# A change to a kernel

A Trainium2 kernel in raw Bass. Each change is traced through the code before it is run; then its result is given, and at the end why.

## The inputs

From the reference program:

~~~python
D_MODEL = 1024
BATCH = 1
SEQ = 256
DEPTH = 1
EPS = 1e-6
CHUNK = 128
SSD_INNER = D_MODEL
SSD_HEADDIM = 64
SSD_HEADS = SSD_INNER // SSD_HEADDIM
SSD_GROUPS = 2
SSD_STATE = 128
SSD_CONV = 4
SSD_CONV_DIM = SSD_INNER + 2 * SSD_GROUPS * SSD_STATE
LRU_WIDTH = D_MODEL
LRU_BLOCKS = 4
LRU_BLOCK = LRU_WIDTH // LRU_BLOCKS
LRU_CONV = 4
LRU_C = 8.0
RET_HEADS = 4
RET_QK_DIM = D_MODEL // (2 * RET_HEADS)
RET_V_DIM = D_MODEL // RET_HEADS
RET_WIDTH = RET_HEADS * RET_V_DIM
ROPE_BASE = 10000.0
FFN_DIM = 3 * D_MODEL
FFN_CONV = 3
N_BRANCHES = 3
IN_SPLITS = (SSD_INNER, SSD_CONV_DIM, SSD_HEADS, LRU_WIDTH, LRU_WIDTH,
             RET_HEADS * RET_QK_DIM, RET_HEADS * RET_QK_DIM, RET_WIDTH, RET_WIDTH,
             N_BRANCHES * D_MODEL)
IN_PROJ_DIM = sum(IN_SPLITS)
DEPTH_2 = 2
CTX_LEN = 256
GRID_W = 64
CONV_W = D_MODEL // 4
CONV_K = 31
MLSTM_DH = 64
MLSTM_W = D_MODEL // 4
MLSTM_HEADS = MLSTM_W // MLSTM_DH
MLSTM_CHUNK = 64
DIFF_DH = 64
Q_BLOCK = 128
def setup_inputs(seed=0):
    out = dict(first_inputs(seed))
    for name, value in second_inputs(seed + 1).items():
        if name != "x":
            out[name + "_2"] = value
    return out
def setup_inputs(seed=0):
    import zlib
    import numpy as np
    out = dict(_drawn_inputs(seed))
    spreads = {}
    factors = {'ssd_conv_b': 3.247,
     'ssd_norm': 4.365,
     'lru_b_a': 8.0,
     'lru_b_i': 8.0,
     'norm_ffn': 3.254,
     'ffn_conv_b': 4.229,
     'norm1_g_2': 5.349,
     'norm2_g_2': 4.538,
     'conv_b_2': 7.593,
     'conv_ln_g_2': 8.0,
     'conv_ln_b_2': 8.0,
     'mlstm_norm_g_2': 8.0,
     'diff_norm_g_2': 7.104,
     'final_g_2': 2.966}
    for name, (base, spread) in spreads.items():
        noise = np.random.default_rng([zlib.crc32(name.encode()), seed]).standard_normal(out[name].shape)
        drawn = base * np.exp(spread * noise) if base else spread * noise
        out[name] = jnp.asarray(drawn.astype(out[name].dtype))
    for name, factor in factors.items():
        out[name] = (out[name] * factor).astype(out[name].dtype)
    return out
~~~

## The kernel

This version passes the check below. Parts that the changes do not touch are left out, as marked.

~~~python
import math
from contextlib import ExitStack
import numpy as np
import concourse.bass as bass
from concourse import mybir
F32 = mybir.dt.float32
F32R = mybir.dt.float32r
U32 = mybir.dt.uint32
ALU = mybir.AluOpType
ACT = mybir.ActivationFunctionType
AX = mybir.AxisListType
P = 128
D = 1024
KT = D // P
T = 256
# ... lines 16 to 24 left out
ML_H, ML_D = 4, 64
# ... lines 26 to 29 left out
def small_columns():
    cols = {}
    at = 0
    def add(name, n):
        nonlocal at
        cols[name] = (at, n)
        at += n
    for name, n in (("norm_mix", 8), ("ssd_conv_w", 48), ("ssd_conv_b", 12), ("ssd_norm", 8), ("ssd_d", 8),
                    ("lru_conv_w", 32), ("lru_conv_b", 8), ("lru_b_a", 8), ("lru_b_i", 8), ("lru_lambda", 8),
                    ("norm_ffn", 8), ("ffn_conv_w", 72), ("ffn_conv_b", 24), ("norm_final", 8), ("final_g", 8),
                    ("cond", 16), ("dt_bias", 1), ("a_log", 1)):
        add(name, n)
    for l in range(LAYERS):
        for name, n in (("ada_b", 48), ("norm1", 8), ("norm2", 8), ("conv_w", 2 * CONV_K), ("conv_b", 2),
                        ("ln_g", 2), ("ln_b", 2), ("gate_b", 1), ("ml_norm", 1), ("df_norm", 1)):
            add(f"{name}{l}", n)
    return cols, at
SMALL, N_SMALL = small_columns()
def const_columns():
    cols = {}
    at = 0
    for name, n in (("ident", P), ("iota", P), ("iota16", 16), ("gather", 24)):
        cols[name] = (at, n)
# ... lines 53 to 61 stand in the diff
N_TABLE = 3072 + RET_H * 384
def shape_tables():
# ... lines 64 to 70 stand in the diff
    i = np.arange(P)
    put(c, CONST, "ident", np.eye(P, dtype=f))
    put(c, CONST, "iota", np.tile(i.astype(f), (P, 1)))
    rot = np.zeros((P, P), f)
    rot[i[1::2], i[0::2]] = -1.0
    rot[i[0::2], i[1::2]] = 1.0
    put(m, MIX, "rot", rot)
    tri = (i[None, :] >= i[:, None]).astype(f)
# ... lines 79 to 88 stand in the diff
    sel = np.zeros((SSD_H, SSD_H, P), f)
    for h in range(SSD_H):
        sel[h, h] = 1.0
    put(t, TABLE, "sel", sel)
    inv = (f(1.0) / (f(10000.0) ** np.linspace(0.0, 1.0, 64, dtype=f))).astype(f)
    ang = (np.arange(T, dtype=f)[:, None] * inv[None]).astype(f).T
    cos, sin = np.repeat(np.cos(ang), 2, 0), np.repeat(np.sin(ang), 2, 0)
    k_scale = f(P ** -0.5)
    put(t, TABLE, "ret_cos", cos)
    put(t, TABLE, "ret_sin", sin)
    put(t, TABLE, "retk_cos", cos * k_scale)
    put(t, TABLE, "retk_sin", sin * k_scale)
    gamma = np.log(1.0 - np.exp2(-5.0 - np.arange(RET_H)))
    s, l = i[:, None], np.arange(T)[None]
# ... lines 103 to 108 left out
    return {"consts": c, "mix_tables": m, "tables": t, "axial": rope.astype(f).reshape(P, 2 * T)}
# ... lines 110 to 117 left out
class Space:
    def __init__(self, tensor, size):
        self.tensor, self.size, self.at = tensor, size, 0
    def take(self, *shape):
        n = int(np.prod(shape))
        assert self.at + n <= self.size, (self.at, n, self.size)
        ap = self.tensor[:, self.at:self.at + n]
        self.at += n
        if len(shape) == 2:
            return ap.rearrange("p (a b) -> p a b", b=shape[1])
        if len(shape) == 3:
            return ap.rearrange("p (a b c) -> p a b c", b=shape[1], c=shape[2])
        return ap
def linker(eng, sem):
    n = [0]
    def link(ins):
        n[0] += 1
        ins.then_inc(sem, 1)
        eng.wait_ge(sem, n[0])
    return link
def build(nc, x, smalls, consts, mix_tables, tables, axial, w_in1, w_lru, w_br, w_o1, w_f1, w_f2, ada, w_in2,
          w_out2, w_q2, keys2, peer_u, peer_v, lam, out):
    ctx = ExitStack()
    with ctx:
        def sb(name, shape):
            return ctx.enter_context(nc.sbuf_tensor(name, shape, F32))
        def pair_of(name, shape):
            at = (nc.sbuf_base + 31) // 32 * 32
            return sb(name, shape), nc.alloc_sbuf_tensor_at(name + "_r", shape, F32R, offset=at)
# ... lines 147 to 158 left out
        arena_at = (nc.sbuf_base + 31) // 32 * 32
        arena = sb("arena", [P, n_arena])
        bank = [ctx.enter_context(nc.psum_tensor(f"bank{i}", [P, 512], F32)) for i in range(8)]
# ... lines 162 to 169 left out
        def mx(name):
            o, n = MIX[name]
            return MT[:, o - mix_at:o - mix_at + n]
# ... lines 173 to 210 left out
        def arrived(pe, n, it=None):
# ... lines 212 to 215 left out
        def product(pe, n, out_ap, rhs, it=None):
# ... lines 217 to 220 left out
        def high(act, n0, m, a_hi):
# ... lines 222 to 224 left out
            act.activation(ring_hi[:, m % NH, :], ring[:, (n0 + m) % NS, :], ACT.Copy).then_inc(a_hi, 1)
        def low(eng, n0, m, a_hi, lows, pre=0):
            slot = (n0 + m) % NS
            eng.wait_ge(a_hi, m + 1 - pre)
            eng.tensor_tensor(ring_lo[:, slot, :], ring[:, slot, :], ring_hi[:, m % NH, :].bitcast(F32),
                              ALU.subtract).then_inc(lows, 1)
# ... lines 231 to 256 left out
        A = Space(arena, n_arena)
        x_in = ctx.enter_context(nc.semaphore("x_in"))
        smalls_in = ctx.enter_context(nc.semaphore("smalls_in"))
        tables_in = ctx.enter_context(nc.semaphore("first_tables_in"))
# ... lines 261 to 271 left out
        def part_high(act, gain, kt, made):
            act.activation(h_hi(kt), xl(kt), ACT.Copy, scale=gain(kt)).then_inc(made, 1)
        def part_low(dve, gain, kt, highs, made):
            dve.wait_ge(highs, kt + 1)
            dve.scalar_tensor_tensor(h_lo(kt), xl(kt), gain(kt), h_hi(kt).bitcast(F32), ALU.mult,
                                     ALU.subtract).then_inc(made, 1)
# ... lines 278 to 284 left out
        MT, mix_at = A.take(512), 0
# ... lines 286 to 302 left out
        mixer_mark = A.at
# ... lines 304 to 325 left out
        kinds += [(ACT.Copy, q_ret, i) for i in range(4)] + [(ACT.Copy, k_ret, i) for i in range(4)]
        kinds += [(ACT.Copy, v_ret, i) for i in range(8)] + [(ACT.Silu, z_gate, i) for i in range(8)]
# ... lines 328 to 346 left out
        pieces += [(MT[:, :], mix_tables[:, 0:512])]
        gain = column("norm_mix")
        side_ready = [ctx.enter_context(nc.semaphore(f"side_ready{i}")) for i in range(NSIDE)]
        with Phase("x_hi", "x_lo", "first_lo", "squares", "sums", "a_root", "by_act", "by_dve", "scaled", "a_chain", "v_chain",
                   "dt_soft", "a_hi", "p_lo", "side_done", "v_pad", "a_cond", "kept", "turned", "v_mods", "v_dt", "a_xbc",
                   "small_t", "v_small", "xs_t", "v_xs", "cb_ps", "v_cb", "bc_ps", "v_seg", "a_exp",
                   "v_m", "y_ps", "v_y", "v_yz", "a_ysq", "ysum", "a_yroot",
                   "v_yn", "rot_ps", "v_rot", "rotated", "vt_ps", "a_vt", "sc_ps", "v_sc", "r_ps",
# ... lines 355 to 358 left out
                small_t, v_small, xs_t, v_xs, cb_ps, v_cb, bc_ps, v_seg, a_exp, v_m, y_ps,
                v_y, v_yz, a_ysq, ysum, a_yroot, v_yn, rot_ps, v_rot, rotated, vt_ps, a_vt,
                sc_ps, v_sc, r_ps, a_y, a_sq, norm_ps, v_inv, a_rroot, v_retn, a_sp, v_sp, gates_ps,
# ... lines 362 to 366 left out
            def _(sp):
# ... lines 368 to 375 left out
                for b in range(NB):
                    stream(sp, b + 1)
                    if 1 <= b <= len(pieces):
                        dst, src = pieces[b - 1]
                        sp.dma_start(dst, src).then_inc(tables_in, 16)
# ... lines 381 to 386 left out
                sp.wait_ge(tables_in, 16 * len(pieces))
            @block.tensor
            def _(pe):
# ... lines 390 to 414 left out
                def turn_small():
                    pe.wait_ge(tables_in, 16 * len(pieces))
# ... lines 417 to 435 left out
                def broadcast(h):
# ... lines 437 to 439 left out
                    pe.matmul(bank[4][:, 0:T], table("sel")[0:SSD_H, h * P:(h + 1) * P], acsT,
                              start=True, stop=True).then_inc(bc_ps, 1)
# ... lines 442 to 453 left out
                def rotate(n):
# ... lines 455 to 459 left out
                    pe.matmul(bank[4][:, 0:T], mx("rot"), qk[n][0], start=True, stop=True).then_inc(rot_ps, 1)
# ... lines 461 to 471 left out
                def scores(h):
# ... lines 473 to 478 left out
                    pe.matmul(bank[5][:, T:384], k_ret[:, h, P:T], q_ret[:, h, P:T], start=True, stop=True).then_inc(sc_ps, 1)
# ... lines 480 to 591 left out
            def _(dve):
# ... lines 593 to 607 left out
                def scale(b, rows=P):
                    dve.wait_ge(blocks_done, n0 + b + 1)
                    ps = bank[b % 3][0:rows, 0:T]
                    return dve.tensor_tensor(ps, ps, rs[0:rows], ALU.mult)
# ... lines 612 to 648 left out
                def mask(g):
                    dve.wait_ge(cb_ps, g + 1)
                    dve.tensor_tensor(cb[:, g, :], bank[5 + g][:, 0:384], mx("causal"), ALU.mult).then_inc(v_cb, 1)
                def segment(h):
                    dve.wait_ge(bc_ps, h + 1)
# ... lines 654 to 681 left out
                def decay(h):
                    dve.wait_ge(sc_ps, h + 1)
# ... lines 684 to 791 left out
            def _(act):
# ... lines 793 to 795 left out
                act.activation(eps[:, 6:7], ones[:, 0:1], ACT.Copy)
# ... lines 797 to 813 left out
                def extras(b):
# ... lines 815 to 831 left out
                    if 39 <= b < 43:
                        p = b - 39
                        act.wait_ge(vt_ps, p + 1)
                        act.activation(v_tok[:, :, 2 * p * P:2 * (p + 1) * P].rearrange("p t (e c) -> p e t c", e=2),
                                       bank[5 + p % 2][:, :].rearrange("p (e t c) -> p e t c", e=2, t=TT),
                                       ACT.Copy).then_inc(a_vt, 1)
# ... lines 838 to 840 left out
                    if 45 <= b < 49:
                        h = b - 45
                        act.wait_ge(r_ps, h + 1)
                        act.activation(y_ret[:, 2 * h:2 * h + 2, :],
                                       bank[6][:, :].rearrange("p (t c) -> p t c", t=2), ACT.Copy).then_inc(a_y, 1)
# ... lines 846 to 895 left out
        def residual(n, rhs, gain=None, streams=(1,), parts=None, norm=None):
# ... lines 897 to 899 left out
            mark = A.at
# ... lines 901 to 955 left out
            A.at = mark
        def output_both(mix, sq, rs, mod):
            n0 = used[0]
            steps = [(s, d) for s in range(2) for d in range(KT)]
            with Phase("by_dve", "c_sq", "c_sum", "c_root", "c_chain", "c_normed", "c_high", "first_hi", "first_lo",
# ... lines 961 to 989 left out
                def _(dve):
# ... lines 991 to 995 left out
                    for i, (s, d) in enumerate(steps):
# ... lines 997 to 1008 left out
                        if 11 <= i < 15:
                            for kt in (2 * i - 22, 2 * i - 21):
                                dve.wait_ge(c_high, kt + 1)
                                dve.scalar_tensor_tensor(H_r[:, kt, 0, :], H[:, kt, 0, :], mod[:, 24 + kt, 0:1],
                                                         H_r[:, kt, 1, :].bitcast(F32), ALU.add, ALU.subtract)
# ... lines 1014 to 1021 left out
        A.at = mixer_mark
# ... lines 1023 to 1027 left out
        XH = nc.alloc_sbuf_tensor_at("h_high", [P, 2, KT, T], F32R, offset=arena_at + 4 * 2 * T)
        A.at = 2 * T + 2 * KT * T
# ... lines 1030 to 1096 left out
        with Phase("lam_in", "by_dve", "v_chain", "v_lam", "a_lam", "v_scale", "a_scale", "c_sq", "c_sum", "c_root", "c_normed",
# ... lines 1098 to 1155 left out
            def _(dve):
# ... lines 1157 to 1172 left out
                for l in range(LAYERS):
                    nl = lambda_of(l)
                    link(dve.tensor_tensor(nl, lam2[:, l, 1:2], lam2[:, l, 0:1], ALU.subtract))
                    link(dve.tensor_scalar(nl, nl, -lambda_init(l), None, ALU.add))
                for d in range(KT):
# ... lines 1178 to 1186 left out
                    if 4 <= d < 6:
                        for kt in range(4 * d - 16, 4 * d - 12):
                            dve.wait_ge(c_high, kt + 1)
                            dve.scalar_tensor_tensor(h_hi(kt), H[:, kt, 0, :], MODS[:, 0, kt, 0:1],
                                                     XH[:, 0, kt, :].bitcast(F32), ALU.add, ALU.subtract)
                    if d == KT - 2:
                        for m in range(NH):
                            low(dve, n0 + 24, m, first_hi, first_lo)
        used[0] += 24
        for l in range(LAYERS):
            last = l == LAYERS - 1
            lam_init = lambda_init(l)
            streams = (1,) if last else (0, 1)
            t0 = T if last else 0
            A.at = 0
            mod = MODS[:, l, :, :]
            nlam = lambda_of(l)
            layer_mark = A.at
            A.at = layer_mark
# ... lines 1206 to 1211 stand in the diff
            acc, csq, crs, u_sig = mix[:, 0:2, :], mix[:, 2:4, :], mix[:, 4, :], mix[:, 5:7, :]
            tmp = mix[:, 7, :].rearrange("p (a b) -> p a b", a=2)
            u_pad = A.take(2, 2, T + CONV_K - 1)
            mq, mk, mo = (A.take(2, 2 * T) for _ in range(3))
            fresh = A.take(2, 2 * T)
            g_tmp = A.take(2 * T)
# ... lines 1218 to 1223 stand in the diff
            v_aug = A.take(4, ML_H, ML_D + 1)
            dv_tok = A.take(4, 4 * P)
            ax_t = A.take(2, T)
            E = A.take(2, 2, 2 * T)
            fg, Lt, on = (E.rearrange("p a b c -> p (a b c)")[0:rows, i * 2 * T:(i + 1) * 2 * T] for i in range(3))
            htmp = A.take(4, ML_D)
            stats = A.take(2, 8)
            rec = A.take(2, 4)
            ms = A.take(32)
            dg = A.take(1)
            wb = A.take(2, 4, 2 * T)
            pT = A.take(2, 2 * T)
            yd = A.take(4, 4 * P)
            hs = A.take(4, ML_H, ML_D)
# ... lines 1238 to 1244 left out
            def at(name, i):
# ... lines 1246 to 1248 left out
            def first_of(b):
                return t0 if names[b][0] in ("sig", "glu", "mo", "mq", "dq") else 0
# ... lines 1251 to 1254 left out
            tiles = list(range(t0 // P, 4))
# ... lines 1256 to 1280 left out
            def valued(s):
                return sum((h > 0 and k < 2) + (h == ML_H) for j, x in enumerate(head_slots) if x <= s for h, k in (divmod(j, 4),))
# ... lines 1283 to 1285 left out
            def spans(d, st):
                if d == 0:
                    r = [(max(st * P, t0), 2 * T)]
                elif st >= 2:
                    r = [(T, (st + 1) * P)]
                elif last:
                    r = [(T, 2 * T)]
                else:
                    r = [(0, 2 * T)] if st == 1 else [(0, P), (T, 2 * T)]
                return r
            def sources(d, tt):
                if d == 0:
                    return list(range(tt + 1))
                return list(range(tt, 2)) if tt < 2 else [0, 1] + list(range(tt, 4))
            n0 = used[0]
# ... lines 1301 to 1319 stand in the diff
                    pool.memset(Mx, 0.0)
                    pool.memset(on, 1.0).then_inc(padded, 1)
                    pool.memset(u_pad, 0.0).then_inc(padded, 1)
                    pool.memset(v_aug, 1.0).then_inc(padded, 1)
                    w = sm(f"conv_w{l}")
                    y = acc[:, 1, t0:].rearrange("p (s t) -> p s t", t=T)
                    part = g_tmp[:, t0:].rearrange("p (s t) -> p s t", t=T)
                    def tap(k):
                        src = u_pad[:, 1, streams[0]:, k:k + T]
                        if k == 0:
                            pool.wait_ge(by_dve, 3)
                            pool.tensor_scalar(y, src, w[:, 1:2], sm(f"conv_b{l}")[:, 1:2], ALU.mult, ALU.add).then_inc(p_tap, 1)
                        else:
                            if k > 1:
                                pool.wait_ge(p_tap, 2 * k - 1)
# ... lines 1335 to 1347 left out
                def _(pe):
                    def evacuated(b):
                        pe.wait_ge(by_act if evac[b] == "act" else by_dve, evac[:b + 1].count(evac[b]))
                    def turn_state():
                        pe.wait_ge(v_state, 1)
                        for tt in range(4):
                            pe.transpose(bank[4][:, tt * rows:(tt + 1) * rows], ig[:, tt * P:(tt + 1) * P],
                                         ident[0:rows, 0:rows])
                        pe.wait_ge(a_en, 1)
                        for tt in range(4):
                            mm = pe.transpose(bank[4][:, (4 + tt) * rows:(5 + tt) * rows], En[:, tt * P:(tt + 1) * P],
                                              ident[0:rows, 0:rows])
                        mm.then_inc(tok_ps, 1)
                    def turn_values(s):
                        b = at(*turn_at[s])
                        pe.wait_ge(by_act, act_of(b))
                        if turned_by(s) > 1:
                            pe.wait_ge(a_vt, turned_by(s) - 1)
                        if any(x < s for x in share_slots):
                            pe.wait_ge(a_pt, sum(x < s for x in share_slots))
                        for tt in range(4):
# ... lines 1369 to 1375 stand in the diff
                        for e, x in enumerate(qk(h)):
                            mm = pe.matmul(bank[5][:, e * T:(e + 1) * T], mx("rot"), x, start=True, stop=True)
                        mm.then_inc(rot_ps, 1)
                    def step(b, s, kt):
                        k = slice(kt * P, (kt + 1) * P)
                        o, hi, lo = bank[b][:, s * T:(s + 1) * T], ring_hi[:, b, k], ring_lo[:, (n0 + b) % NS, k]
                        pe.matmul(o, hi, XH[:, s, kt, :], start=(kt == 0), stop=False)
                        pe.matmul(o, hi, H_r[:, kt, s, :], start=False, stop=False)
                        return pe.matmul(o, lo, XH[:, s, kt, :], start=False, stop=(kt == KT - 1))
                    def half_block(b, half):
                        a = first_of(b)
                        o = bank[bank_of(b)][:, a:].rearrange("p (s t) -> p s t", t=T)
                        hi, lo = ring_hi[:, b % NH, :], ring_lo[:, (n0 + b) % NS, :]
                        for kt in range(4 * half, 4 * half + 4):
                            k = slice(kt * P, (kt + 1) * P)
                            pe.matmul(o, hi[:, k], XH[:, a // T:, kt, :], start=(kt == 0), stop=False)
                            pe.matmul(o, hi[:, k], H_r[:, kt, a // T:, :], start=False, stop=False)
                            mm = pe.matmul(o, lo[:, k], XH[:, a // T:, kt, :], start=False, stop=(kt == KT - 1))
                        if half:
                            mm.then_inc(blocks_done, 1)
                    def broadcast(h, d):
# ... lines 1397 to 1406 stand in the diff
                            pe.wait_ge(by_act, max(act_of(at("mk", h // 2)), act_of(at("mq", h // 2))))
                        if st < 2:
                            pe.wait_ge(v_z, 8 * h + 4 + 4 * st)
                        else:
                            pe.wait_ge(v_w, 8 * h + 2 * st - 2)
                        pe.matmul(bank[2 + st % 2][:, t0:], mk[r, h // 2, st * P:(st + 1) * P], mq[r, h // 2, t0:],
                                  start=True, stop=True).then_inc(sc_ps, 1)
                    def values(h, d, s):
                        pe.wait_ge(v_w, 8 * h + 8)
                        if h or d:
                            pe.wait_ge(v_h, 2 * h + d)
                        else:
                            pe.wait_ge(v_tok, 1)
                        if attended(s):
# ... lines 1421 to 1427 left out
                        mm.then_inc(pv_ps, 1)
                    def head(h, k, s):
                        if h and k < 2:
                            values(h - 1, k, s)
                        if h == ML_H:
# ... lines 1433 to 1456 left out
                    def attend(n):
# ... lines 1458 to 1462 left out
                        if valued(attend_slots[n]):
                            pe.wait_ge(v_h, valued(attend_slots[n]))
                        nk = keys_of(n) // P
                        for k in range(nk):
                            mm = pe.matmul(bank[4][:, 384:512], pT[:, n % 2, k * P:(k + 1) * P], dv_tok[:, k, h * P:(h + 1) * P],
                                           start=(k == 0), stop=(k == nk - 1))
                        mm.then_inc(o_ps, 1)
                    def mean_of(dst, x, sem, ready):
                        for i in range(2):
                            if ready is not None:
                                pe.wait_ge(ready, i + 1)
                            mm = pe.matmul(dst, ones[:, :], x[:, i, t0:], start=(i == 0), stop=(i == 1))
                        mm.then_inc(sem, 1)
                    def between(s):
                        if s == conv_at[0]:
# ... lines 1478 to 1480 left out
                            mean_of(bank[bank_of(nb - 2)][:, t0:], acc, mean_ps, None)
                        if s == conv_at[1]:
                            pe.wait_ge(v_cent, 2)
                            mean_of(bank[bank_of(nb - 2)][:, t0:], csq, var_ps, a_csq)
# ... lines 1485 to 1521 left out
                    pe.wait_ge(v_hn, 1)
                    for b in range(2):
# ... lines 1524 to 1526 left out
                        mm.then_inc(ht_ps, 1)
# ... lines 1528 to 1531 left out
                    mm.then_inc(ht_ps, 1)
                @block.scalar
                def _(act):
                    link = linker(act, a_chain)
                    def keep_values(s):
                        name, i = turn_at[s]
                        act.wait_ge(vt_ps, turned_by(s))
                        if name == "mv":
                            act.wait_ge(padded, 3)
                            act.activation(v_aug[:, :, 2 * i:2 * i + 2, 0:ML_D],
                                           bank[7][:, :].rearrange("p (t h e) -> p t h e", t=4, h=2), ACT.Copy).then_inc(a_vt, 1)
                        else:
                            act.activation(dv_tok[:, :, i * P:(i + 1) * P],
                                           bank[7][:, :].rearrange("p (t c) -> p t c", t=4), ACT.Copy).then_inc(a_vt, 1)
                    def evacuate(b):
# ... lines 1547 to 1556 left out
                        act.activation(dst, bank[bank_of(b)][:, a:], ACT.Sigmoid if name == "sig" else ACT.Copy,
                                       scale=ML_D ** -0.5 if name == "mk" else 1.0).then_inc(by_act, 1)
                    def decays(h, d):
                        for st in range(4):
                            act.wait_ge(v_z, 8 * h + 4 * d + st + 1)
                            for lo, hi in spans(d, st):
                                w = act.activation(wb[:, d, st, lo:hi], wb[:, d, st, lo:hi], ACT.Exp, scale=-1.0)
                            w.then_inc(a_w, 1)
# ... lines 1565 to 1573 left out
                    def keep_weights(n):
# ... lines 1575 to 1578 left out
                        act.activation(pT[:, n % 2, 0:nk], bank[7][:, 0:nk], ACT.Copy).then_inc(a_pt, 1)
# ... lines 1580 to 1586 left out
                    def between(s):
                        if s == conv_at[0] + 1:
                            for i in range(2):
                                act.wait_ge(v_cent, i + 1)
                                act.activation(csq[:, i, t0:], acc[:, i, t0:], ACT.Square, scale=T ** -0.5).then_inc(a_csq, 1)
                        if s == root_at:
                            act.wait_ge(var_ps, 1)
                            act.activation(crs[:, t0:], bank[bank_of(nb - 2)][:, t0:], ACT.Sqrt, bias=eps[:, 0:1]).then_inc(a_root, 1)
                            act.wait_ge(by_act, act_of(nb - 1))
                            act.activation(mo[:, :, t0:], mo[:, :, t0:], ACT.Sigmoid).then_inc(a_mo, 1)
                        if s in turn_at:
                            keep_values(s)
                        for h, k in heads_at(s):
                            if h < ML_H and k < 2:
# ... lines 1601 to 1607 left out
                        if s == root_at + 2:
                            act.wait_ge(v_mean, 1)
                            act.activation(ms[:, 4 * tiles[0]:16], ms[:, 4 * tiles[0]:16], ACT.Sqrt).then_inc(a_mean, 1)
# ... lines 1611 to 1613 left out
                    for kt in range(KT):
                        act.wait_ge(n_normed, kt + 1)
                        act.activation(XH[:, 1, kt, :], hl(kt), ACT.Identity, bias=mod[:, kt, 1:2]).then_inc(n_high, 1)
                    for b in range(nb):
                        if b >= NH:
                            between(2 * b)
                        if evac[b] == "act":
                            evacuate(b)
                        if b + NH < nb:
                            high(act, n0, b + NH, a_hi)
                        if b == 0:
                            act.wait_ge(by_dve, 1)
                            link(act.activation(Lt, fg, ACT.Abs))
                            link(act.activation(Lt, Lt, ACT.Exp, scale=-1.0))
# ... lines 1628 to 1633 stand in the diff
                    for s in range(2 * nb, slots):
                        between(s)
                    squares(N - 1)
                    act.wait_ge(v_dmean, 1)
                    act.activation(ms[:, 16 + 4 * tiles[0]:32], ms[:, 16 + 4 * tiles[0]:32], ACT.Sqrt).then_inc(a_dmean, 1)
                    for i in range(2):
                        act.wait_ge(v_norm, i + 1)
                        act.activation(mix[:, i, t0:], acc[:, i, t0:], ACT.Silu, bias=sm(f"ln_b{l}")[:, i:i + 1])
                    act.wait_ge(ht_ps, 3)
                    for h in range(2):
                        act.activation(mix[:, 4 + h, t0:], bank[4 + h][:, t0:], ACT.Copy, scale=dg)
                @block.vector
                def _(dve):
                    link = linker(dve, v_chain)
                    def part(kt):
                        dve.wait_ge(n_high, kt + 1)
                        dve.scalar_tensor_tensor(h_lo(kt), hl(kt), mod[:, kt, 1:2], XH[:, 1, kt, :].bitcast(F32),
                                                 ALU.add, ALU.subtract).then_inc(n_low, 1)
# ... lines 1652 to 1659 left out
                    gb = sm(f"gate_b{l}")
                    dve.wait_ge(blocks_done, n0 + 1)
                    dve.tensor_scalar(ig, bank[0][0:36, :], gb[0:36], None, ALU.add)
                    dve.tensor_scalar(fg, bank[0][64:100, :], gb[64:100], None, ALU.add).then_inc(by_dve, 1)
                    dve.wait_ge(a_soft, 1)
                    dve.wait_ge(padded, 1)
                    link(dve.scalar_tensor_tensor(Lt, fg, 0.0, Lt, ALU.min, ALU.subtract))
                    def scans(dst, op, data0, data1, initial):
                        f, r = slice(0, 4), slice(32, 36)
                        dve.tensor_tensor_scan(dst[f], data0[f], data1[f], initial, op[0], op[1])
                        link(dve.tensor_tensor_scan(dst[r, T - 1::-1], data0[r, T - 1::-1], data1[r, T - 1::-1],
                                                    initial, op[0], op[1]))
                        link(dve.tensor_tensor_scan(dst[r, 2 * T - 1:T - 1:-1], data0[r, 2 * T - 1:T - 1:-1],
                                                    data1[r, 2 * T - 1:T - 1:-1], dst[r, 0:1], op[0], op[1]))
# ... lines 1674 to 1680 stand in the diff
                        dve.wait_ge(by_act, act_of(at("sig", i)))
                        dve.wait_ge(blocks_done, n0 + glu + 1)
                        dve.tensor_tensor(u_pad[:, i, streams[0]:, CONV_K // 2:CONV_K // 2 + T],
                                          bank[bank_of(glu)][:, t0:].rearrange("p (s t) -> p s t", t=T),
                                          u_sig[:, i, t0:].rearrange("p (s t) -> p s t", t=T), ALU.mult).then_inc(by_dve, 1)
                    dve.wait_ge(by_dve, 3)
                    w = sm(f"conv_w{l}")
                    y = acc[:, 0, t0:].rearrange("p (s t) -> p s t", t=T)
                    def tap(k):
                        src = u_pad[:, 0, streams[0]:, k:k + T]
                        if k == 0:
                            dve.tensor_scalar(y, src, w[:, 0:1], sm(f"conv_b{l}")[:, 0:1], ALU.mult, ALU.add).then_inc(v_tap, 1)
                        else:
                            dve.wait_ge(v_tap, k)
                            dve.scalar_tensor_tensor(y, src, w[:, 2 * k:2 * k + 1], y, ALU.mult, ALU.add).then_inc(v_tap, 1)
                    def keep_tokens():
# ... lines 1697 to 1702 stand in the diff
                        for e, x in enumerate(qk(h)):
                            dve.tensor_tensor(tmp[:, e, :], bank[5][:, e * T:(e + 1) * T], ax_t[:, 1, :], ALU.mult).then_inc(v_rot, 1)
                            link(dve.tensor_tensor(x, x, ax_t[:, 0, :], ALU.mult))
                            dve.wait_ge(v_rot, 2 * h + e + 1)
                            r = dve.tensor_tensor(x, x, tmp[:, e, :], ALU.add)
                        r.then_inc(roped, 1)
                    def exponents(h, d):
                        c = 32 * d + h
                        dve.wait_ge(bc_ps, 2 * h + d + 1)
                        if h:
                            dve.wait_ge(pv_ps, 2 * (h - 1) + d + 1)
                        for st in range(4):
                            a, b = st * P, (st + 1) * P
                            u = u_tok[:, st, c:c + 1]
                            for lo, hi in spans(d, st):
                                if lo <= a and b <= hi:
                                    w = dve.scalar_tensor_tensor(wb[:, d, st, a:b], bank[2 + d][:, a:b], u,
                                                                 mx("zanti" if d else "zcausal"), ALU.subtract, ALU.max)
# ... lines 1721 to 1723 left out
                                for x, y in rest:
                                    if x < y:
                                        w = dve.tensor_scalar(wb[:, d, st, x:y], bank[2 + d][:, x:y], u, 0.0, ALU.subtract, ALU.max)
                            w.then_inc(v_z, 1)
                    def weigh(h, st):
                        dve.wait_ge(sc_ps, 4 * h + st + 1)
                        for d in range(2):
                            dve.wait_ge(a_w, 8 * h + 4 * d + st + 1)
# ... lines 1732 to 1734 left out
                            w.then_inc(v_w, 1)
                    def finish(h, d):
                        c, a = 32 * d + h, tiles[0]
                        dve.wait_ge(pv_ps, 2 * h + d + 1)
# ... lines 1739 to 1744 left out
                        if d == 0:
                            dve.tensor_tensor(hs[:, a:4, h, :], ps[:, :, 0:ML_D], rb, ALU.mult).then_inc(v_h, 1)
                        else:
                            dve.tensor_tensor(htmp[:, a:4, :], ps[:, :, 0:ML_D], rb, ALU.mult).then_inc(v_h, 1)
                            dve.wait_ge(v_h, 2 * h + 2)
                            link(dve.tensor_tensor(hs[:, a:4, h, :], hs[:, a:4, h, :], htmp[:, a:4, :], ALU.add))
                            link(dve.tensor_tensor(htmp[:, a:4, :], hs[:, a:4, h, :], hs[:, a:4, h, :], ALU.mult))
                            link(dve.tensor_reduce(ms[:, 0:16].rearrange("p (t h) -> p t h", h=ML_H)[:, a:4, h],
                                                   htmp[:, a:4, :], AX.X, ALU.add))
                    def head(h, k):
                        if h and k < 2:
                            finish(h - 1, k)
                        if h == ML_H:
# ... lines 1758 to 1784 left out
                    def centre():
# ... lines 1786 to 1788 left out
                        for i in range(2):
                            dve.scalar_tensor_tensor(acc[:, i, t0:], bank[bank_of(nb - 2)][:, t0:], -1.0 / T, acc[:, i, t0:],
                                                     ALU.mult, ALU.add).then_inc(v_cent, 1)
                    def head_roots():
                        a = 4 * tiles[0]
                        link(dve.tensor_scalar(ms[:, a:16], ms[:, a:16], 1.0 / ML_D, EPS, ALU.mult, ALU.add))
                        dve.reciprocal(ms[:, a:16], ms[:, a:16]).then_inc(v_mean, 1)
                    def invert_root(half):
                        dve.wait_ge(a_root, 1)
                        n = (2 * T - t0) // 2
                        o = t0 + half * n
                        link(dve.reciprocal(crs[:, o:o + n], crs[:, o:o + n]))
                    def scale_conv():
                        for i in range(2):
                            dve.scalar_tensor_tensor(acc[:, i, t0:], acc[:, i, t0:], sm(f"ln_g{l}")[:, i:i + 1], crs[:, t0:],
                                                     ALU.mult, ALU.mult).then_inc(v_norm, 1)
                    def scale_heads():
                        a = tiles[0]
                        hv = hs[:, a:4, :, :].rearrange("p t h e -> p (t h) e")
                        dve.wait_ge(a_mean, 1)
                        dve.tensor_tensor(hv, hv, ms[:, 4 * a:16].unsqueeze(2).to_broadcast([P, 4 * tall, ML_D]),
                                          ALU.mult).then_inc(v_hn, 1)
# ... lines 1811 to 1846 left out
                    dve.reciprocal(dmean[:, 4 * a:16], dmean[:, 4 * a:16]).then_inc(v_dmean, 1)
                    dve.wait_ge(a_mo, 1)
                    for b in range(2):
                        dve.wait_ge(ht_ps, b + 1)
                        dve.scalar_tensor_tensor(mix[:, 2 + b, t0:], bank[2 + b][:, t0:], sm(f"ml_norm{l}"), mo[:, b, t0:],
                                                 ALU.mult, ALU.mult)
                    dve.wait_ge(a_dmean, 1)
# ... lines 1854 to 1857 left out
                    dve.wait_ge(ht_ps, 3)
                    for h in range(2, DF_H):
                        dve.tensor_scalar(mix[:, 4 + h, t0:], bank[4 + h][:, t0:], dg, None, ALU.mult)
            used[0] += nb
            A.at = mix_mark
            sq = A.take(KT, T)
            if last:
                residual(8, lambda kt: mix[:, kt, t0:], gain=lambda d, s: mod[:, 16 + d, s:s + 1], streams=streams,
# ... lines 1866 to 1868 left out
            A.at = layer_mark
            for s in streams:
                A.at = 0
# ... lines 1872 to 1883 left out
                S = A.take(NK, T)
                W_hi, W_lo = (nc.alloc_sbuf_tensor_at(f"w_{part}{l}{s}", [P, 4, T], F32R,
                                                      offset=arena_at + 4 * (A.at + i * 4 * T))
# ... lines 1887 to 1916 left out
                with Phase("keys_in", "by_q", "s_ps", "a_s", "v_read", "v_diff", "a_e", "v_found", "t_ps", "a_t",
                           "v_chain", "a_hi", "p_lo", "a_gelu", "v_col", "v_hot", "a_hot", "g_ps", "v_g", "a_rest", "v_late", "v_ulo", "v_lo", "a_whi",
                           "v_w", "e_sq", "e_sum", "e_root", "e_norm", "e_high", "e_chain", "n_root", "n_normed", "n_high", "n_low") as (
                        block, keys_in, by_q, s_ps, a_s, v_read, v_diff, a_e, v_found, t_ps, a_t,
                        v_chain, a_hi, p_lo, a_gelu, v_col, v_hot, a_hot, g_ps, v_g, a_rest, v_late, v_ulo, v_lo, a_whi, v_w,
# ... lines 1922 to 1930 left out
                    def _(pool):
                        def low(m, it=None):
                            pool.wait_ge(a_hi, turns(it, m + 1 - NH))
                            slot = (n0 + m) % NS
                            pool.tensor_tensor(ring_lo[:, slot, :], ring[:, slot, :], ring_hi[:, m % NH, :].bitcast(F32),
                                               ALU.subtract).then_inc(p_lo, 1)
# ... lines 1937 to 1942 left out
                    def _(pe):
# ... lines 1944 to 1985 left out
                        def down(c, it=None):
                            m = v0 + c
                            pe.wait_ge(v_lo, turns(it, c + 1))
                            pe.wait_ge(v_w, turns(it, c + 1))
# ... lines 1990 to 2060 left out
                    def _(act):
                        def high(m, it=None):
# ... lines 2063 to 2065 left out
                            act.activation(ring_hi[:, m % NH, :], ring[:, (n0 + m) % NS, :], ACT.Copy).then_inc(a_hi, 1)
                        def gelu(c, it=None):
                            act.wait_ge(blocks_done, turns(it, n0 + u0 + c + 1))
                            row = S[:, c, :] if it is None else S[:, bass.ds(it * 12 + c, 1), :].rearrange("p a t -> p (a t)")
                            act.activation(row, bank[4 + c % 4][:, 0:T], ACT.Gelu).then_inc(a_gelu, 1)
                            high(u0 + c + NH, it)
                        def keep_scores(n):
                            for b in range(4):
                                act.wait_ge(s_ps, 2 * n + b % 2 + 1)
                                act.activation(SC[n][:, 8 * (b % 2) + b // 2:8 * (b % 2) + 8:2, :],
                                               bank[b][:, :].rearrange("p (h n) -> p h n", h=4), ACT.Copy).then_inc(a_s, 1)
# ... lines 2077 to 2079 left out
                        def keep_found(n):
                            act.wait_ge(t_ps, n + 1)
                            act.activation(R[:, :, n * P:(n + 1) * P],
                                           bank[0][:, 0:256].rearrange("p (a b) -> p a b", a=2), ACT.Copy)
                            act.activation(wts[:, n * P:(n + 1) * P], bank[0][:, 256:384], ACT.Copy).then_inc(a_t, 1)
# ... lines 2085 to 2090 left out
                        for b in range(8):
                            act.wait_ge(blocks_done, n0 + b + 1)
                            act.activation(qT[:, b, :], bank[4 + b % 4][:, 0:T], ACT.Copy).then_inc(by_q, 1)
# ... lines 2094 to 2122 left out
                        def keep_rest(q):
                            act.wait_ge(v_g, q + 1)
                            f = first_row[q]
                            act.activation(S[:, f:, 4 * q:4 * q + 4],
                                           bank[q % 4][:, :].rearrange("p (t k) -> p k t", t=4)[:, f:, :],
                                           ACT.Copy).then_inc(a_rest, 1)
                        def weights(c, it=None):
# ... lines 2130 to 2132 left out
                            act.activation(W_hi[:, c % 4, :], w, ACT.Copy).then_inc(a_whi, 1)
# ... lines 2134 to 2175 left out
                    def _(dve):
# ... lines 2177 to 2199 left out
                        def part(kt):
                            dve.wait_ge(n_high, kt + 1)
                            dve.scalar_tensor_tensor(x_lo_[:, kt, :], H[:, kt, s, :], mod[:, 24 + kt, s:s + 1],
                                                     x_hi_[:, kt, :].bitcast(F32), ALU.add, ALU.subtract).then_inc(n_low, 1)
# ... lines 2204 to 2212 left out
                        for n in range(TT):
# ... lines 2214 to 2231 left out
                            dve.tensor_tensor(t, t, zsum[:, 1, :].unsqueeze(2).to_broadcast([P, PEER_H, TOPK]),
                                              ALU.subtract).then_inc(v_diff, 1)
# ... lines 2234 to 2268 left out
                        def low_up(c):
# ... lines 2270 to 2272 left out
                            dve.tensor_tensor(ring_lo[:, slot, :], ring[:, slot, :], ring_hi[:, m % NH, :].bitcast(F32),
                                              ALU.subtract).then_inc(v_ulo, 1)
                        def split(c, it=None):
# ... lines 2276 to 2279 left out
                            dve.tensor_tensor(W_lo[:, c % 4, :], w, W_hi[:, c % 4, :].bitcast(F32),
                                              ALU.subtract).then_inc(v_w, 1)
                        def low(c, it=None):
# ... lines 2283 to 2285 left out
                            dve.tensor_tensor(ring_lo[:, slot, :], ring[:, slot, :], ring_hi[:, m % NH, :].bitcast(F32),
                                              ALU.subtract).then_inc(v_lo, 1)
# ... lines 2288 to 2311 left out
                        def early_dve(k):
# ... lines 2313 to 2319 left out
                            if ahead and 18 <= k < 22:
                                for kt in (2 * k - 36, 2 * k - 35):
                                    dve.wait_ge(e_high, kt + 1)
                                    dve.scalar_tensor_tensor(e_lo[:, kt, :], H[:, kt, e, :], e_shift[:, kt, :],
                                                             e_hi[:, kt, :].bitcast(F32), ALU.add, ALU.subtract)
# ... lines 2325 to 2346 left out
                with Phase("a_y", "t_ps", "v_x", "first_hi", "first_lo", "y_squares") as (
# ... lines 2348 to 2352 left out
                    def _(act):
                        for c in range(2):
                            for t in range(TT):
                                act.activation(y_tok[:, t, c * 512:(c + 1) * 512], bank[2 * t + c][:, :],
                                               ACT.Copy).then_inc(a_y, 1)
# ... lines 2358 to 2387 left out
        A.at = 0
# ... lines 2389 to 2417 left out
def lay_out(i):
    z = np.zeros
# ... lines 2420 to 2457 left out
    for l in range(LAYERS):
# ... lines 2459 to 2469 left out
        for row, k in ((0, 0), (64, 1), (32, 2), (96, 3)):
            gb[row:row + 4, 0] = g[k]
            gw[:, row:row + 4] = mg[:, 4 * k:4 * k + 4]
# ... lines 2473 to 2490 left out
def kernel(**inputs):
# ... lines 2492 to 2499 left out
    build(nc, ap["x"], ap["smalls"], ap["consts"], ap["mix_tables"], ap["tables"], ap["axial"], ap["w_in1"], ap["w_lru"], ap["w_br"],
# ... lines 2501 to 2504 left out
~~~

## The check

Each version is built for the chip and then run in the instruction-level simulator with its race detector on. The run must end, and the outputs must be finite and agree with the reference within bounds. A version can fail by a data race, a semaphore race, a deadlock, NaN or inf, wrong values, a read of memory that it has not written, or a refusal by the build. The simulator fills memory that was never written with NaN and refuses most reads of bytes that still belong to an earlier tile. The race detector takes semaphore waits and drains, with what follows from them, as order. Queue order serves between TensorE's matmuls and transposes, except in the row-tile case below; on another engine it does not order a compute instruction's write after an earlier compute instruction's read, whatever the distance. It also counts as data races, when nothing orders them, two engines on one PSUM bank and 32-partition quadrant, reads included; two matmuls from different row tiles of one tiling mode into one bank and quadrant; and two Pool instructions in which different Q7 cores both read or both write the same 16 partitions, the cores being counted from each operand's start partition. A wait on an engine's compute instruction covers its earlier compute instructions. Most reads of SBUF or PSUM bytes last written under another tensor's name are refused, padding included.

## Change 1, to the kernel above

~~~diff
--- before.py
+++ after.py
@@ -53,9 +53,8 @@
         at += n
     return cols, at
 CONST, N_CONST = const_columns()
-MIX = {"causal": (0, 384), "rot": (384, P), "selm": (512, ML_H * P),
-       "zcausal": (512 + ML_H * P, P), "zanti": (640 + ML_H * P, P)}
-N_MIX = 768 + ML_H * P
+MIX = {"causal": (0, 384), "rot": (384, P), "zcausal": (512, P), "zanti": (640, P), "selm": (768, 2 * ML_H * P)}
+N_MIX = 768
 MIX_LATE = MIX["rot"][0]
 TABLE = {"sel": (0, SSD_H * P), "ret_cos": (2048, T), "ret_sin": (2304, T), "retk_cos": (2560, T),
          "retk_sin": (2816, T), "ret_mask": (3072, RET_H * 384)}
@@ -64,7 +63,7 @@
     f = np.float32
     c = np.zeros((P, N_CONST), f)
     t = np.zeros((P, N_TABLE), f)
-    m = np.zeros((P, N_MIX), f)
+    m = np.zeros((P, N_MIX + MIX['selm'][1]), f)
     def put(a, cols, name, v):
         o, n = cols[name]
         a[:v.shape[0], o:o + n] = v.reshape(v.shape[0], n)
@@ -79,10 +78,11 @@
     put(m, MIX, "causal", np.concatenate([tri, np.ones((P, P), f), tri], 1))
     put(m, MIX, "zcausal", (1.0 - tri) * f(1e4))
     put(m, MIX, "zanti", (i[None, :] > i[:, None]).astype(f) * f(1e4))
-    selm = np.zeros((36, ML_H, P), f)
+    selm = np.zeros((100, ML_H, 2, P), f)
     for r in range(ML_H):
-        selm[r, r] = 1.0
-        selm[32 + r, r] = 1.0
+        for row in (r, 64 + r):
+            selm[row, r, 0] = 1.0
+            selm[32 + row, r, 1] = 1.0
     put(m, MIX, "selm", selm)
     put(c, CONST, "iota16", np.tile(np.arange(16, dtype=f), (P, 1)))
     put(c, CONST, "gather", np.tile(np.eye(32, 24, dtype=f), (4, 1)))
@@ -1206,6 +1206,8 @@
             A.at = 2 * T
             XW = A.take(KT * 2 * T)
             lat_gain, lat_eps = (mod[:, 8:16, 1:2], eps[:, 0:1]) if last else (fold_gain.unsqueeze(2), eps[:, 3:4])
+            selm_r = nc.alloc_sbuf_tensor_at(f"selm_r{l}", [P, ML_H, 2, P], F32R, offset=arena_at + 4 * A.at)
+            A.take(2 * ML_H * P)
             MT, mix_at = A.take(N_MIX - MIX_LATE), MIX_LATE
             mix = A.take(8, 2 * T)
             mix_mark = A.at
@@ -1218,6 +1220,7 @@
             dq, dk = (A.take(4, 2 * T) for _ in range(2))
             ig = A.take(2 * T)[0:36]
             rows = 36
+            stack_r = nc.alloc_sbuf_tensor_at(f"stack_r{l}", [P, 2 * T], F32R, offset=arena_at + 4 * A.at)
             Bt, Mx, En = (A.take(2 * T)[0:rows] for _ in range(3))
             u_tok = A.take(4, rows)
             en_tok = A.take(4, rows)
@@ -1301,19 +1304,21 @@
             with Phase("by_act", "by_dve", "padded", "tables_in", "v_tap", "p_tap", "a_hi", "a_soft", "v_state", "a_en",
                        "tok_ps", "v_tok", "vt_ps", "a_vt", "rot_ps", "v_rot", "roped", "v_chain", "a_chain", "mean_ps",
                        "v_cent", "a_csq", "var_ps", "a_root", "v_norm", "n_root", "n_normed", "n_high", "n_low", "p_lo",
-                       "bc_ps", "sc_ps", "v_z", "a_w", "v_w", "pv_ps", "v_h", "v_hn", "ht_ps", "v_mean", "a_mean", "v_dmean", "a_dmean",
+                       "bc_ps", "sc_ps", "v_z", "a_w", "v_w", "pv_ps", "v_h", "v_hn", "ht_ps", "v_mean", "a_mean", "v_dmean", "a_dmean", "a_stack", "v_stack",
                        "ds_ps", "v_max", "a_exp", "v_p", "pt_ps", "a_pt", "o_ps", "v_o", "a_sq", "v_yn", "a_mo") as (
                     block, by_act, by_dve, padded, tables_in, v_tap, p_tap, a_hi, a_soft, v_state, a_en,
                     tok_ps, v_tok, vt_ps, a_vt, rot_ps, v_rot, roped, v_chain, a_chain, mean_ps,
                     v_cent, a_csq, var_ps, a_root, v_norm, n_root, n_normed, n_high, n_low, p_lo,
-                    bc_ps, sc_ps, v_z, a_w, v_w, pv_ps, v_h, v_hn, ht_ps, v_mean, a_mean, v_dmean, a_dmean,
+                    bc_ps, sc_ps, v_z, a_w, v_w, pv_ps, v_h, v_hn, ht_ps, v_mean, a_mean, v_dmean, a_dmean, a_stack, v_stack,
                     ds_ps, v_max, a_exp, v_p, pt_ps, a_pt, o_ps, v_o, a_sq, v_yn, a_mo):
                 @block.sync
                 def _(sp):
-                    sp.dma_start(MT, mix_tables[:, MIX_LATE:]).then_inc(tables_in, 16)
+                    sp.dma_start(MT, mix_tables[:, MIX_LATE:N_MIX]).then_inc(tables_in, 16)
+                    sel_at, sel_n = MIX["selm"]
+                    sp.dma_start(pT.rearrange("p a b -> p (a b)"), mix_tables[:, sel_at:sel_at + sel_n]).then_inc(tables_in, 16)
                     sp.dma_start(ax_t.rearrange("p a b -> p (a b)"), axial).then_inc(tables_in, 16)
                     stream(sp, nb)
-                    sp.wait_ge(tables_in, 32)
+                    sp.wait_ge(tables_in, 48)
                 @block.gpsimd
                 def _(pool):
                     pool.memset(Bt, 0.0)
@@ -1369,7 +1374,7 @@
                             mm = pe.transpose(bank[7][:, tt * P:(tt + 1) * P], fresh[:, fresh_of[b] % 2, tt * P:(tt + 1) * P], ident)
                         mm.then_inc(vt_ps, 1)
                     def rotate(h):
-                        pe.wait_ge(tables_in, 32)
+                        pe.wait_ge(tables_in, 48)
                         pe.wait_ge(by_act, max(act_of(at("dq", h)), act_of(at("dk", h))))
                         if h:
                             pe.wait_ge(a_exp, 2 * per_head * h)
@@ -1397,10 +1402,11 @@
                         if h:
                             pe.wait_ge(v_w, 8 * h - 2 + 2 * d)
                         else:
-                            pe.wait_ge(v_state, 1)
+                            pe.wait_ge(a_stack, 2)
+                            pe.wait_ge(v_stack, 1)
                             evacuated(2 + d)
-                        pe.matmul(bank[2 + d][:, t0:], mx("selm")[32 * d:32 * d + 4, h * P:(h + 1) * P],
-                                  Mx[32 * d:32 * d + 4, t0:], start=True, stop=True).then_inc(bc_ps, 1)
+                        pe.matmul(bank[2 + d][:, t0:], selm_r[0:100, h, d, :], stack_r[0:100, t0:],
+                                  start=True, stop=True).then_inc(bc_ps, 1)
                     def products(h, st):
                         r = slice((h % 2) * 64, (h % 2) * 64 + 64)
                         if st == 0:
@@ -1628,6 +1634,10 @@
                             act.activation(Lt, Lt, ACT.Ln, bias=1.0).then_inc(a_soft, 1)
                         if b == 5:
                             act.wait_ge(v_state, 1)
+                            act.activation(stack_r[0:rows, :], Mx, ACT.Copy).then_inc(a_stack, 1)
+                            act.wait_ge(tables_in, 48)
+                            act.activation(selm_r.rearrange("p a b c -> p (a b c)")[0:100],
+                                           pT.rearrange("p a b -> p (a b)")[0:100], ACT.Copy).then_inc(a_stack, 1)
                             act.activation(En, En, ACT.Exp, scale=-1.0).then_inc(a_en, 1)
                         if b >= NH:
                             between(2 * b + 1)
@@ -1674,7 +1684,8 @@
                     scans(Bt, (ALU.mult, ALU.add), on, Lt, 0.0)
                     link(dve.tensor_tensor(ig, ig, Bt, ALU.subtract))
                     scans(Mx, (ALU.max, ALU.max), ig, ig, 0.0)
-                    dve.tensor_tensor(En, Bt, Mx, ALU.add).then_inc(v_state, 1)
+                    link(dve.tensor_tensor(En, Bt, Mx, ALU.add))
+                    dve.memset(stack_r[32:64, :], 0.0).then_inc(v_state, 1)
                     dve.wait_ge(padded, 2)
                     for i in range(2):
                         glu = at("glu", i)
@@ -1697,6 +1708,8 @@
                         dve.wait_ge(tok_ps, 1)
                         dve.tensor_copy(u_tok.rearrange("p a b -> p (a b)"), bank[4][:, 0:4 * rows])
                         link(dve.tensor_copy(en_tok.rearrange("p a b -> p (a b)"), bank[4][:, 4 * rows:8 * rows]))
+                        dve.wait_ge(a_stack, 1)
+                        dve.tensor_tensor(stack_r[64:100, :], Mx, stack_r[0:rows, :].bitcast(F32), ALU.subtract).then_inc(v_stack, 1)
                         dve.memset(rec, 0.0).then_inc(v_tok, 1)
                     def rope(h):
                         dve.wait_ge(rot_ps, h + 1)
~~~

### Trace

1. The diff in order.
- `MIX` now has rot at 384, zcausal at 512, zanti at 640 and selm at 768 with 1024 columns. `N_MIX` is 768, and `m` is 1792 wide.
- selm becomes (100, 4, 2, 128).
- `selm_r` (F32R, 1024 columns) is laid in the arena before `MT`. `MT` shrinks to 384 columns.
- `stack_r` (F32R, 512 columns) is laid at the address of `Bt`.
- Semaphores `a_stack` and `v_stack` are new.
- SP loads selm into `pT`, so `tables_in` ends at 48. `rotate` and the SP tail wait for 48.
- `broadcast` waits for `a_stack` 2 and `v_stack` 1, and multiplies `selm_r` by `stack_r` over 100 rows.
- At b == 5 ACT copies Mx to `stack_r[0:36]` and pT to `selm_r[0:100]`.
- DVE links En, then memsets `stack_r[32:64]` and raises `v_state`.
- `keep_tokens` writes `stack_r[64:100]`.

2. Tables. The first phase loads columns 0:512 into a 512-column `MT`, which gives causal 0:384 and rot 384:512, as `mx` expects with `mix_at` 0. The late `MT` takes 384:768, so rot sits at 0, zcausal at 128 and zanti at 256, ending at 384. selm covers 768:1792. `v.reshape(100, 1024)` fits its 1024 columns. The `pT` destination is 2 × 512 = 1024 columns, equal to `sel_n`.

3. Does the selector pick the right rows? For head r and d = 0 the ones are at rows r and 64 + r. For d = 1 they are at 32 + r and 96 + r, at most 99. `stack_r` rows 0:36 hold the rounded Mx and rows 64:100 hold the remainder, so the forward rows 0..3 and the reverse rows 32..35 each meet both halves. The product is hi + lo. This is the same split that the ring weights use, and the selector value 1.0 survives rounding. The values therefore agree closely with the old fp32 product.

4. Are all 100 contracted rows finite and written under `stack_r`? Rows 0:36 come from ACT. Rows 4:32 of Mx are zero from `pool.memset(Mx, 0.0)`, and DVE waits `padded` 1 before its scans. Rows 36:64 come from the memset. Rows 64:100 come from the subtract, with zeros at 68:96. ACT overwrites rows 32:36 after the memset. `selm_r[0:100]` is written whole by ACT from pT, whose zero rows arrive by DMA. No row is missing, and no old name is read through the new ones.

5. `stack_r` overlays `Bt`. The last printed read of `Bt` is `tensor_tensor(En, Bt, Mx, ALU.add)`. That instruction is now linked, so DVE waits for its completion before the memset touches rows 32:36. ACT writes 0:36 after `v_state` 1, which the memset raises, and this covers the En read. En's in-place Exp and the `ig` transposes wait for the same `v_state`, so they are ordered too.

6. The subtract. Both inputs, Mx and `stack_r[0:rows]`, start at partition 0, so the quadrant hazard that the Trainium skill describes under VectorE does not arise. The output starts at 64 with 36 partitions, and the memset at 32 has 32. `wait_ge(a_stack, 1)` covers the ACT write of the high half. The subtract writes F32R from a bitcast input, the form of `low`. The memset takes an F32R destination; the Trainium skill does not say whether that dtype is refused, and no printed line refuses it.

7. Semaphores. `a_stack` is raised twice, both by ACT in order: 1 for `stack_r`, 2 for `selm_r`. PE waits for 2 and DVE for 1. `v_stack` has one increment. `tables_in` gets three increments of 16, and the printed waits are all 48, so none can be met by a subset of the DMAs. Is there a left-out wait still at 32? No printed line shows one. Exponents need `MT` on DVE: `bc_ps` follows PE's `a_stack` 2, and ACT had passed `tables_in` 48.

8. pT is reused. ACT reads it at b == 5, and `keep_weights` later writes it from ACT, where queue order alone does not serve. The first share comes after the first scores of attention head 0. `rotate(0)` waits for `by_act` of dq and dk, and rope and scores follow. The ACT exponentials then raise `a_exp`, and the weights and the pT transposes follow from those. Waits on that chain cover ACT instructions issued after b == 5, provided dq and dk are evacuated after block 5. The list of `names` is left out, but the gates, sig and glu blocks already fill the first five in layer 0, and with one mv block the first six in the last layer. The DMA into pT comes at the head of the phase like the one into `ax_t`, and no printed line touches pT before.

9. Could the new wait in `broadcast` close a cycle? `v_stack` needs `keep_tokens`, which needs `tok_ps` from `turn_state`. `turn_state` needs `a_en`, raised by ACT at b == 5 after `v_state` and `tables_in` 48. ACT's two new copies wait for nothing from PE. On DVE `exponents(0, 0)` reads `u_tok`, so `keep_tokens` has to stand before it. On PE the place of `turn_state` against `broadcast(0, 0)` is left out. If it stood later, PE would wait for itself. The old broadcast read `mx("selm")` with no table wait of its own, which suggests that it follows `rotate(0)` or another wait, late in the queue. No printed line shows the bad order.

10. The matmul itself. Both operands are F32R with 100 rows from partition 0, and the output is `bank[2 + d][:, t0:]`, at most 512 fp32, one bank. `evacuated(2 + d)` remains for h = 0, and the `v_w` wait for h > 0. `stack_r` and `selm_r` have no later printed writer, so heads 1 to 3 read the same bytes. For the last layer t0 = 256 and the slice stays inside 512.

11. Space. The arena grows by 1024 + 384 − 896 = 512 columns, 2 KiB. Summing the printed takes up to `hs` gives about 36,449 columns, near 146 KB. `n_arena` is left out, so the assert in `take` cannot be settled. The `stack_r` offset is 20472 × 4 = 81888 bytes, a multiple of 32. Names carry `l`, so the two layers do not clash.

12. Weighing. No printed line gives a certain fault. The remaining risks are the unseen place of `turn_state`, the arena size, and the F32R memset. The riskiest new access is the ACT write of `stack_r[0:36]` over `Bt`; it is closed by the linked En add and `act.wait_ge(v_state, 1)`. The forecast is a pass.

Verdict before the run: it passes the check (chance of passing: 69 in 100).

### Result

The version was refused by the build.

~~~text
AssertionError: memset: ap has dtype dt.float32r, which MEMSET cannot write (the compiler back end fails NEFF generation with NCC_IXCG864, an ISA check); memset a float32 bitcast of the access pattern instead, ap.bitcast(dt.float32), which fills it with the constant's float32 bits (a float32r matmul truncates the low 12 mantissa bits of whatever the tile holds)
  line 2513, in kernel: build(nc, ap["x"], ap["smalls"], ap["consts"], ap["mix_tables"], ap["tables"], ap["axial"], ap["w_in1"], ap["w_lru"], ap["w_br"],
  line 1655, in build: @block.vector
  line 1688, in _: dve.memset(stack_r[32:64, :], 0.0).then_inc(v_state, 1)
~~~

## Trying a fix

Steps 6 and 12 left this open as a risk. The message says that MEMSET cannot write dt.float32r, and its frame names line 1688, `dve.memset(stack_r[32:64, :], 0.0).then_inc(v_state, 1)`. Change 1 added that line and allocated `stack_r` as F32R. A fill is needed: `broadcast` contracts rows 0:100, while ACT fills 0:36 and the later subtract fills 64:100, so rows 36:64 have no other writer. A repair can write the same zero bits through a float32 view of the same tensor. A bitcast at the memset does this, and the matmul keeps its F32R operand and its tensor name. Writing through `Bt` would put the bytes under another name. The other printed memsets, of `Bt`, `Mx`, `on`, `u_pad`, `v_aug` and `rec`, have float32 destinations.

~~~diff
--- before.py
+++ after.py
@@ -1686,5 +1686,5 @@
                     scans(Mx, (ALU.max, ALU.max), ig, ig, 0.0)
                     link(dve.tensor_tensor(En, Bt, Mx, ALU.add))
-                    dve.memset(stack_r[32:64, :], 0.0).then_inc(v_state, 1)
+                    dve.memset(stack_r[32:64, :].bitcast(F32), 0.0).then_inc(v_state, 1)
                     dve.wait_ge(padded, 2)
                     for i in range(2):
~~~

The destination becomes float32, which the message names as accepted, and zero has the same bits in both dtypes. Rows, semaphore counts and order stay: the linked `En` add precedes the memset, and ACT follows it through `v_state`. The assembly had already passed the first layer's printed takes, so their space fits. What remains is what the refusal hid: the left-out place of `turn_state` against `broadcast(0, 0)`, and the early DMA into `pT`. Neither shows a printed fault, so a pass is likely. Chance of passing: 84 in 100.

The patched version passed the check.

The run confirms that the float32 view is accepted and that nothing else fails the check; the patched version was not run on a chip. The patch cures the fault for the check: rows 36:64 are still written. It adds no wait, and gives up no overlap and no part of the change. The forecast's "had already passed the first layer's printed takes" goes too far: `sq = A.take(KT, T)` comes after line 1688.

## Why change 1 failed

The rule comes from the assertion and concerns this instruction, not every writer: ACT copies and VectorE subtracts already write F32R tiles such as `ring_hi` and `ring_lo`. The selector is zero on rows 36:64, but without a fill those bytes would still be last written under another tensor's name, and the read would be refused. Before the change the product read `Mx` itself, four rows at a time, as float32, so no padding rows and no fill of an F32R tile were needed.

On a chip. The build refuses this version, so no program exists and nothing reaches a chip.

The trace in hindsight. Step 6 reached the faulty line and let it go because "no printed line refuses it." Silence was taken as permission. The comparison with `low` holds for the subtract, but `low` is a `tensor_tensor` and says nothing of MEMSET. The printed code showed the dtype in the allocation of `stack_r` and a constant fill with no `bitcast(F32)`, a new combination of instruction and dtype in this kernel. Step 12 named it as a risk, yet ranked the write over `Bt` as the riskiest new access. Its sentence "No printed line gives a certain fault" is false, since line 1688 is printed and the build refuses it, and so its forecast of a pass was wrong.

Steps 4 and 5 describe an order built on the memset. The patched version keeps that memset and that order, and it passed. The sums in step 11 recount correctly: 20,472 columns before `stack_r`, and 36,449 up to and including `hs`. The place of `turn_state` and the arena size, left open in steps 9 and 11, are not changed by the patch and did not stop the patched version.

To carry over. When a change retypes a buffer to float32r or adds a constant fill to one, check each writing instruction against that dtype: MEMSET is refused on float32r even where copies and subtracts into such tiles build.
